# A change to a kernel

A Trainium2 kernel in raw Bass. Each change is traced through the code before it is run; then its result is given, and at the end why.

## The inputs

From the reference program:

~~~python
D_MODEL = 1024
BATCH = 1
SEQ = 512
DEPTH = 1
FOX_HEADS = 8
FOX_HEAD_DIM = 64
FOX_WIDTH = FOX_HEADS * FOX_HEAD_DIM
DIFF_HEADS = 4
DIFF_QK_DIM = 64
DIFF_V_DIM = 2 * DIFF_QK_DIM
DIFF_WIDTH = DIFF_HEADS * DIFF_V_DIM
BRANCH_WIDTH = 512
N_BRANCHES = 2
BLOCK_Q = 128
ROPE_THETA = 10000.0
NORM_EPS = 1e-6
SUBLN_EPS = 1e-5
SPLIT_SIZES = [
    FOX_WIDTH,
    FOX_WIDTH,
    FOX_WIDTH,
    FOX_HEADS,
    FOX_WIDTH,
    DIFF_HEADS * 2 * DIFF_QK_DIM,
    DIFF_HEADS * 2 * DIFF_QK_DIM,
    DIFF_WIDTH,
    DIFF_WIDTH,
    N_BRANCHES * D_MODEL,
]
N_IN = sum(SPLIT_SIZES)
SPLIT_POINTS = [int(v) for v in np.cumsum(SPLIT_SIZES)[:-1]]
MEM_LEN = 256
A_HEADS = 8
A_HEAD_DIM = 64
A_WIDTH = A_HEADS * A_HEAD_DIM
MOBA_BLOCK = 256
MOBA_TOPK = 3
Q_BLOCK = 128
G_HEADS = 4
G_WIDTH = D_MODEL - A_WIDTH
G_HEAD_V = G_WIDTH // G_HEADS
G_KEY_WIDTH = G_WIDTH // 2
G_HEAD_K = G_KEY_WIDTH // G_HEADS
G_GATE_RANK = 16
G_GATE_NORM = 16.0
G_CHUNK = 64
X_HEADS = 4
def setup_inputs(seed=0):
    out = dict(first_inputs(seed))
    for name, value in second_inputs(seed + 1).items():
        if name != "x":
            out[name + "_2"] = value
    return out
def setup_inputs(seed=0):
    import zlib
    import numpy as np
    out = dict(_drawn_inputs(seed))
    spreads = {}
    factors = {'b_gate_2': 3.925,
     'g_norm_2': 4.151,
     'norm_xattn_2': 8.0,
     'norm_mem_2': 8.0,
     'norm_mlp_2': 6.568}
    for name, (base, spread) in spreads.items():
        noise = np.random.default_rng([zlib.crc32(name.encode()), seed]).standard_normal(out[name].shape)
        drawn = base * np.exp(spread * noise) if base else spread * noise
        out[name] = __import__('jax').numpy.asarray(drawn.astype(out[name].dtype))
    for name, factor in factors.items():
        out[name] = (out[name] * factor).astype(out[name].dtype)
    return out
~~~

## The kernel

This version passes the check below. Parts that the changes do not touch are left out, as marked.

~~~python
from contextlib import ExitStack
import math
import numpy as np
import concourse.bass as bass
from concourse import mybir
F32 = mybir.dt.float32
F32R = mybir.dt.float32r
BF16 = mybir.dt.bfloat16
I32 = mybir.dt.int32
ALU = mybir.AluOpType
ACT = mybir.ActivationFunctionType
AX = mybir.AxisListType.X
# ... lines 13 to 124 left out
FILLING = {"fox": [("qa", 2, 0, 4, 2), ("ka", 2, 8, 4, 2), ("za", 0, 16, 5, 4)],
# ... lines 126 to 143 left out
    at = filling_at(attention, m)
# ... lines 145 to 168 left out
def make_plan():
# ... lines 170 to 174 left out
    p.attention("fox_pv", "AD", 32, 1, "fox")
# ... lines 176 to 212 left out
S0 = {"fox": 0, "diff": 32, "moba": 64, "x": 96}
R0 = {"norm1": 0, "fox": 8, "diff": 40, "mix": 56, "moba": 64, "mem": 96, "nx": 100, "x": 108, "nmlp": 124}
H0 = {"norm1": 0, "mix": 4, "mem": 8, "nx": 10, "nmlp": 14}
Q0 = {"norm1": 0, "mix": 4, "mem": 8, "nx": 10, "nmlp": 14, "final": 18}
V0 = {"fox": 0, "diff": 32, "moba": 48, "x": 80}
# ... lines 218 to 239 left out
def two_blocks_kernel(nc, a, out):
# ... lines 241 to 254 left out
    with ExitStack() as ctx:
# ... lines 256 to 268 left out
        def sem(name):
            return ctx.enter_context(nc.semaphore(name))
# ... lines 271 to 273 left out
        B = {}
# ... lines 275 to 279 left out
        B |= region(
            [("q_st", act8, F32R), ("k_hh", act8, F32R), ("k_l", act8, F32R),
# ... lines 282 to 304 left out
            [("pad_t", [P, 2 * T], F32), ("t_lo", [P, 4, T], F32R)],
            [("g_a", [P, 4, PT_COLS], F32), ("g_kd", [P, 2, T], F32), ("pad_k", [P, P_COLS - 2 * T], F32),
             ("g_kx", [P, 2, 3, P], F32)],
            [("s_sq", [P, 4, PT_COLS], F32R)],
            [("pad_q", [P, 4 * PT_COLS + P_COLS], F32), ("q_one", [P, 2, T], F32R)],
            [("pad_b", [P, 4 * PT_COLS + P_COLS], F32), ("bias_a", [P, 9 * 256], F32R)],
            [("h_m2", [P, 2, D], F32), ("gain2", [P, 2, D], F32), ("junk2", [P, D], BF16),
             ("mem_lo", [P, KT, MEM], F32R), ("xpt_hi", [P, 2 * T], F32R), ("xpt_lo", [P, 2 * T], F32R),
             ("xp", [P, NT, MEM], F32)],
            [("pad_n", [P, 4608], F32), ("h_m3", [P, 2, D], F32)],
            [("wd_a", [P, 2, HALF], F32), ("u2", [P, 2, T], F32), ("u3", [P, 2, T], F32),
             ("wd_b", [P, 6, HALF], F32)])
        B |= region(
            [("y_0", [P, NT, T], F32), ("y_1", [P, NT, T], F32)],
            [("gain", [P, 2, D], F32), ("junk", [P, D], BF16), ("junk_y", [P, T], BF16), ("lam_v", [P, 4, HD], F32)],
            [("x_res", [P, NT, D], F32)])
        ident = sb("ident", [P, P], F32)
        flip = sb("flip", [P, P], F32R)
        ones = sb("ones", [P, P], F32)
        ones_r = sb("ones_r", [P, P], F32R)
        bias_c = sb("bias_c", [P, 256], F32R)
        ident_b = sb("ident_b", [P, P], BF16)
        future_b = sb("future_b", [P, P], BF16)
        c_row = sb("c_row", [P, T], F32R)
        b_forget = sb("b_forget", [P, 1], F32)
        g_subln = sb("g_subln", [P, 1], F32)
        b_gate = sb("b_gate", [P, 2], F32)
        g_gain = sb("g_gain", [P, 1], F32)
        rp_table = sb("rp_table", [P, 8], F32)
        lam_d = sb("lam_d", [P, 2], F32)
        lam_e = sb("lam_e", [P, 2], F32)
        neg_lam = sb("neg_lam", [P, 1], F32)
        minus_half = sb("minus_half", [P, 1], F32)
        eps_n = sb("eps_n", [P, 2], F32)
        act_one = sb("act_one", [P, 1], F32)
        sumsq = sb("sumsq", [P, 26, 2], F32)
        var = sb("var", [P, 26], F32)
        rstd = sb("rstd", [P, 26], F32)
        neg_max = sb("neg_max", [P, 112], F32)
        denom = sb("denom", [P, 112], F32)
        rden = sb("rden", [P, 112], F32)
        g_tail = sb("g_tail", [P, 2, NT], F32)
        lin = ctx.enter_context(nc.psum_tensor("lin", [P, 4, T], F32))
        sc = ctx.enter_context(nc.psum_tensor("sc", [P, 2, T], F32))
        tr = ctx.enter_context(nc.psum_tensor("tr", [P, 2, T], F32))
        w_loaded = [sem(f"w_loaded{i}") for i in range(2)]
        w_slot_free = sem("w_slot_free")
        w_hi_s = sem("w_hi_s")
        w_lo_s = sem("w_lo_s")
        ones_made = sem("ones_made")
        gain_rows = sem("gain_rows")
        gain_spread = sem("gain_spread")
        lin_step = sem("lin_step")
        act_evac = sem("act_evac")
        dve_evac = sem("dve_evac")
        consts_made = sem("consts_made")
        small_in = sem("small_in")
        x_in_s = [sem(f"x_in{t}") for t in range(NT)]
        sq_done = sem("sq_done")
        var_done = sem("var_done")
        rstd_done = sem("rstd_done")
        h_ready = sem("h_ready")
        tr_done = sem("tr_done")
        tr_hi = sem("tr_hi")
        tr_lo = sem("tr_lo")
        s_done = sem("s_done")
        s_max = sem("s_max")
        s_exp = sem("s_exp")
        s_rec = sem("s_rec")
        s_norm = sem("s_norm")
        pd_done = sem("pd_done")
        y_norm = sem("y_norm")
        dve_self = sem("dve_self")
        act_self = sem("act_self")
        pool_self = sem("pool_self")
        small_in2 = sem("small_in2")
        gain_in = [sem(f"gain_in{i}") for i in range(6)]
        lam_exp = sem("lam_exp")
        lam_ready = sem("lam_ready")
        lam_times = sem("lam_times")
# ... lines 385 to 390 stand in the diff
        k_empty = sem("k_empty")
        k_twice = sem("k_twice")
        za_silu = sem("za_silu")
        zb_silu = sem("zb_silu")
        ya_gated = sem("ya_gated")
        yb_gated = sem("yb_gated")
        rope_in = sem("rope_in")
        rot_mul = sem("rot_mul")
        rope_done = sem("rope_done")
        rope_hi = sem("rope_hi")
        rope_lo = sem("rope_lo")
        sq_t = sem("sq_t")
        sq_lo = sem("sq_lo")
        sum_t = sem("sum_t")
        sums_read = sem("sums_read")
        root_done = sem("root_done")
        cross_done = sem("cross_done")
        cross_read = sem("cross_read")
        level_done = sem("level_done")
        level_read = sem("level_read")
        pv_done = sem("pv_done")
        pv_read = sem("pv_read")
        y_hi_s = sem("y_hi_s")
        y_lo_s = sem("y_lo_s")
        mg_sum = sem("mg_sum")
        mg_hi = sem("mg_hi")
        mg_lo = sem("mg_lo")
        x_again = [sem(f"x_again{t}") for t in range(NT)]
        post_var = sem("post_var")
        post_root = sem("post_root")
        x1_ready = sem("x1_ready")
        x1_parked = sem("x1_parked")
        x1_back = [sem(f"x1_back{t}") for t in range(NT)]
        gla_in = sem("gla_in")
        gla_const = sem("gla_const")
        beta_ready = sem("beta_ready")
        beta_out = sem("beta_out")
        bias_in = sem("bias_in")
        gla_ln = sem("gla_ln")
        gd_done = sem("gd_done")
        ge_done = sem("ge_done")
        gz_done = sem("gz_done")
        mem_in_s = sem("mem_in_s")
        u_hi_s = sem("u_hi_s")
        u_lo_s = sem("u_lo_s")
        wd_loaded = [sem(f"wd_loaded{i}") for i in range(8)]
        t1_made = sem("t1_made")
        t2_made = [sem(f"t2_made{i}") for i in range(2)]
        t3_made = [sem(f"t3_made{i}") for i in range(2)]
        t4_made = [sem(f"t4_made{i}") for i in range(2)]
        u_square = sem("u_square")
        s_made = sem("s_made")
        m1_copied = sem("m1_copied")
        down_read = sem("down_read")
        gain_copied = sem("gain_copied")
        partial_added = sem("partial_added")
        final_ready = sem("final_ready")
        out_done = sem("out_done")
        def as_f32(ap):
            return ap.bitcast(F32)
        def blocks(buf, slot, i):
            base = buf[:, slot, P * i:P * i + P]
            return bass.AP(base.tensor, base.offset, [list(base.ap[0]), [PT_STRIDE, i + 1], [1, P]])
        def diagonal(buf, slot):
            return buf[:, slot, :].rearrange("p (a b) -> p a b", b=P)[:, 0:13:4, :]
        def queries(place, h):
            return B["qk2"][:, h // 2, 0, h % 2, :] if place == 2 else B["q_st"][:, h, :]
        def keys(place, h):
            return B["qk2"][:, h // 2, 1, h % 2, :] if place == 2 else B["k_hh"][:, h, :]
        def keys_rest(place, h):
            return B["qk2"][:, h // 2, 2, h % 2, :] if place == 2 else B["k_l"][:, h, :]
        def values_of(name):
            return B["v_hl2" if name == "va2" else "v_hl"]
        def place_of(name):
            return 2 if name in ("qa2", "ka2") else 0
        def x_probs(part, h):
            if h % 2 == 0:
                return B["xpt_" + part][:, :].rearrange("p (j q) -> p j q", j=2)
            return B["xq_" + part][:, 0:2, :]
        def y_split(n):
# ... lines 471 to 508 left out
        def raw_ready(engine, u, off=None):
            r = RAW[u]
            engine.wait_ge(w_loaded[r % 2], 16 * (r // 2 + 1) + (off or HERE).half * 8)
        def split_done(engine, u, off=HERE):
            engine.wait_ge(w_lo_s, u + 1 + off.half)
        def slot_free(engine, u, off=None):
# ... lines 515 to 526 left out
        def down_step(it, n, part=1):
# ... lines 528 to 542 left out
        def _(sp):
# ... lines 544 to 574 left out
            for u in range(U["out1"][0], U["mlp"][0]):
# ... lines 576 to 584 left out
                elif u == U["kx"][0]:
                    sp.wait_ge(s_done, S0["moba"] + 32)
# ... lines 587 to 621 left out
                    continue
                cols = slice(0, T) if n == 3 else slice(0, D)
                sp.wait_ge(final_ready, n + 1)
                sp.dma_start(x_out[:, t, cols], B["x_res"][:, t, cols]).then_inc(out_done, 16)
            sp.wait_ge(out_done, 16 * (NT + 1))
            sp.wait_ge(x1_parked, 16 * NT)
            sp.wait_ge(beta_out, 32)
        @block.gpsimd
        def _(pool):
            own = [0]
            def link(ins):
                own[0] += 1
                ins.then_inc(pool_self, 1)
                pool.wait_ge(pool_self, own[0])
            def root(n):
                pool.wait_ge(var_done, n + 1)
                pool.tensor_tensor(rstd[:, n:n + 1], var[:, n:n + 1], minus_half[:, :], ALU.pow)\
                    .then_inc(rstd_done, 1)
            def normalise(v, s, p):
                pool.wait_ge(s_rec, v + 1)
                pool.tensor_scalar(p, p, rden[:, s:s + 1], 1.0, ALU.mult, ALU.mult).then_inc(s_norm, 1)
            pool.memset(ones[:, :], 1.0).then_inc(ones_made, 1)
            pool.wait_ge(ones_made, 1)
            for buf, value in ((ident[:, :], 0.0), (as_f32(ones_r[:, :]), 1.0), (as_f32(flip[:, :]), 0.0), (ident_b[:, :], 0.0),
                               (future_b[:, :], 0.0), (minus_half[:, :], -0.5),
                               (eps_n[:, 0:1], SUBLN_EPS), (eps_n[:, 1:2], EPS)):
                link(pool.memset(buf, value))
            for buf, sign, base in ((ident[:, :], -1, 0), (flip[:, :], 1, 1 - P), (ident_b[:, :], -1, 0)):
                link(pool.affine_select(out=buf, in_=as_f32(buf) if buf.dtype == F32R else buf, compare_op=ALU.not_equal, fill=1.0,
                                        base=base, pattern=[[sign, P]], channel_multiplier=1))
            pool.affine_select(out=future_b[:, :], in_=future_b[:, :], compare_op=ALU.is_ge, fill=FAR, base=0,
                               pattern=[[-1, P]], channel_multiplier=1).then_inc(consts_made, 1)
            for t in range(NT):
                root(N0["norm1"] + t)
            emptied = [0]
            def empty_rows(place, heads):
                for h in heads:
                    other = 64 - 64 * (h % 2)
                    pool.memset(as_f32(keys_rest(place, h)[other:other + 64]), 0.0).then_inc(k_empty, 1)
                    emptied[0] += 1
                    pool.wait_ge(k_empty, emptied[0])
            pool.wait_ge(rstd_done, N0["norm1"] + 4)
            for n in range(2):
                pool.memset(as_f32(B["q_one"][64 - 64 * n:128 - 64 * n, n, :]), 1.0).then_inc(q_ones, 1)
                pool.wait_ge(q_ones, n + 1)
            empty_rows(0, range(8))
            def queries_with_ones(h):
                rows = slice(64 * (h % 2), 64 * (h % 2) + 64)
                pool.wait_ge(act_evac, AN[G["qa"][h // 2]])
                if h >= 2:
                    pool.wait_ge(s_done, S0["fox"] + 4 * (h - 1))
                pool.tensor_copy(B["q_one"][rows, h % 2, :], queries(0, h)[rows]).then_inc(q_copied, 1)
                pool.wait_ge(q_copied, h + 1)
            def keys_twice(n, c):
                for head in range(2):
                    own, other = 64 * head, 64 - 64 * head
                    k = keys(n, 2 * c + head)
                    pool.tensor_copy(k[other:other + 64], k[own:own + 64]).then_inc(k_twice, 1)
                    pool.wait_ge(k_twice, 8 * n + 2 * c + head + 1)
            def keys_of(name, n, c):
                pool.wait_ge(act_evac, AN[G[name][c]])
                keys_twice(n, c)
            def causal_norm(name, keys, place, behind, after_tile=lambda m: None):
                for m in range(32):
                    i, n = m % 4, P * (m % 4 + 1)
                    normalise(V0[name] + m, S0[name] + m, B["p0"][:, P_OFF[i]:P_OFF[i] + n])
                    if m in behind:
                        pool.wait_ge(s_norm, V0[name] + m + 1)
                        keys_of(keys, place, 2 + behind.index(m))
                    after_tile(m)
            for h in range(2):
                queries_with_ones(h)
            pool.wait_ge(c_ready, 1)
            for h in range(8):
                other = 64 - 64 * (h % 2)
                pool.dma_start(keys_rest(0, h)[other:other + 2], c_row[h:h + 33:32, :]).then_inc(c_spread, 16)
            for c in range(2):
                keys_of("ka", 0, c)
            def next_queries(m):
                if m % 4 == 3 and m // 4 + 2 < 8:
# ... lines 702 to 707 stand in the diff
                    pool.wait_ge(rope_in, 32)
                t_b = B["t_b"][:, c % 2, :]
                pool.tensor_tensor(t_b, t_b, B["rope_s"][:, :], ALU.mult).then_inc(rot_mul, 1)
                pool.wait_ge(rot_mul, c + 1)
                if c >= 6:
                    pool.wait_ge(rope_hi, c - 1)
                    keys_twice(1, c - 6)
            for c in range(2, 4):
                pool.wait_ge(rope_hi, c + 5)
                keys_twice(1, c)
            for w in range(16):
                i, n, s = w % 4, P * (w % 4 + 1), S0["diff"] + 2 * w
                pool.wait_ge(s_rec, V0["diff"] + w + 1)
                pool.tensor_scalar(rden[:, s + 1:s + 2], rden[:, s + 1:s + 2], neg_lam[:, :], 1.0, ALU.mult, ALU.mult)\
                    .then_inc(lam_times, 1)
                normalise(V0["diff"] + w, s, B["p0"][:, P_OFF[i]:P_OFF[i] + n])
            pool.wait_ge(y_lo_s, 8)
            pool.dma_start(B["gain"][:, 0, :], row("g_post")).then_inc(gain_in[1], 16)
            pool.dma_start(B["gain"][:, 1, :], row("norm_mix_2")).then_inc(gain_in[2], 16)
            for pair in range(2):
                for t in (2 * pair, 2 * pair + 1):
                    r = N0["post"] + t
                    pool.wait_ge(post_var, t + 1)
                    pool.tensor_tensor(rstd[:, r:r + 1], var[:, r:r + 1], minus_half[:, :], ALU.pow)\
                        .then_inc(post_root, 1)
                for t in (2 * pair, 2 * pair + 1):
                    root(N0["mix"] + t)
            pool.wait_ge(lin_step, ST[G["out1"][7]])
            link(pool.memset(B["g_keep"][:, :], 1.0))
            link(pool.memset(B["g_keep"][:, 0:T:P], 0.0))
            pool.wait_ge(x1_parked, 16 * NT)
            pool.wait_ge(tr_done, R0["mix"] + 8)
            for h in range(4):
                ins = pool.memset(diagonal(B["g_a"], h), 0.0)
            ins.then_inc(gla_const, 1)
            pool.wait_ge(gd_done, 2)
            pool.wait_ge(beta_out, 32)
            empty_rows(2, range(4))
            for c in range(2):
                keys_of("ka2", 2, c)
            pool.wait_ge(pv_done, 4)
            empty_rows(2, range(4, 8))
            causal_norm("moba", "ka2", 2, (12, 21))
            for t in range(2):
                root(N0["mem"] + t)
            for t in range(NT):
                root(N0["nx"] + t)
            for m in range(16):
                normalise(V0["x"] + m, S0["x"] + m, B["xp"][:, m % 4, :])
            for t in range(NT):
                root(N0["nmlp"] + t)
            for it in range(FF_CHUNKS):
                for part in range(2):
                    pool.wait_ge(t1_made, 2 * it + part + 1)
                    pool.wait_ge(wd_loaded[2 * B22 + part], 16 * (it + 1))
                    pool.dma_start(wd(B12, part), wd(B22, part), accum_op=ALU.add).then_inc(t3_made[part], 16)
                for part in range(2):
                    pool.wait_ge(t3_made[part], 16 * (it + 1))
                    split_done(pool, down_half(it, 0, part))
                    pool.dma_start(wd(B11, part), wd(B12, part), accum_op=ALU.add).then_inc(t2_made[part], 16)
                for part in range(2):
                    pool.wait_ge(t2_made[part], 16 * (it + 1))
                    split_done(pool, down_half(it, 2, part))
                    pool.dma_start(wd(B21, part), wd(B11, part), accum_op=ALU.add).then_inc(t4_made[part], 16)
            for n in range(NT):
                root(N0["final"] + n)
        @block.tensor
        def _(pe):
            def bank(g, cols=T):
                return lin[:, g % 4, 0:cols]
            def claim(g, off=HERE):
                k = g - 4
                if k < 0:
                    return
                if "D" in K_[k]:
                    pe.wait_ge(dve_evac, DN[k] + off.dve)
                else:
                    pe.wait_ge(act_evac, AN[k] + off.act)
            def three(o, lh, ll, rh, rl, start, stop):
                pe.matmul(o, lh, rh, start=start, stop=False)
# ... lines 788 to 941 left out
            def stacked_scores(s, place, h, i, extra=None, q_rest=None):
# ... lines 943 to 951 left out
                pe.matmul(o, q, keys_rest(place, h)[:, 0:n], start=False, stop=True).then_inc(s_done, 1)
# ... lines 953 to 1002 left out
                            x_value_quarter(at.group)
                        else:
                            t_product(phase, n0 + at.group, KT * at.part // span, KT * (at.part + 1) // span, hh, hl)
                    if values_head(m) is not None:
                        values(values_head(m))
            pe.wait_ge(ones_made, 1)
            for n in range(WARM):
                pe.matmul(lin[:, 3, 0:P], ones[:, :], ones[:, :], start=True, stop=True)
            pe.wait_ge(gain_in[0], 16)
            pe.wait_ge(gain_rows, 1)
            for j in range(2):
                mm = pe.matmul(sc[:, j, :], ones[0:97, :], B["gain"][0:97, 0, T * j:T * j + T], start=True, stop=True)
            mm.then_inc(gain_spread, 1)
            pe.wait_ge(consts_made, 1)
            hh, hl = B["h_hi"], B["h_lo"]
            for n in range(2 * WARM):
                pe.matmul(lin[:, 3, 0:P], ident_b[:, :], future_b[:, :], start=True, stop=True)
            for t in range(2):
                turn_tile("norm1", t, B["x_m"][:, t, :])
            def value_block(t, q, lo_last=True):
                u, g = U["va"][q], G["va"][0]
                wh, wl = slots(u, 2)
                o, c = bank(g + t), slice(P * t, P * t + P)
                if q == 0:
                    claim(g + t)
                    if t >= 2:
                        pe.wait_ge(tr_lo, norm1_lo((1, 0), (1, 1)))
                pe.wait_ge(w_hi_s, u + 1)
                pe.wait_ge(tr_hi, R0["norm1"] + 2 * t + q // 2 + 1)
                for k in range(2):
                    pe.matmul(o, hh[:, 2 * q + k, c], wh[:, k, :], start=(q == 0 and k == 0), stop=False)
                def by_rest_of_w(last):
                    split_done(pe, u)
                    for k in range(2):
                        mm = pe.matmul(o, hh[:, 2 * q + k, c], wl[:, k, :], start=False, stop=(last and q == 3 and k == 1))
                    return mm
                def by_rest_of_h(last):
                    pe.wait_ge(tr_lo, norm1_lo((t, q // 2)))
                    for k in range(2):
                        mm = pe.matmul(o, hl[:, 2 * q + k, c], wh[:, k, :], start=False, stop=(last and q == 3 and k == 1))
                    return mm
                if lo_last:
                    by_rest_of_w(False)
                    mm = by_rest_of_h(True)
                else:
                    by_rest_of_h(False)
                    mm = by_rest_of_w(True)
                if q == 3 or t == 3:
                    mm.then_inc(lin_step, 1)
            for t in range(2):
                value_block(t, 0)
            for t in range(2):
                value_block(t, 1, lo_last=False)
            turn_tile("norm1", 2, B["x_m"][:, 2, :])
            value_block(2, 0)
            turn_tile("norm1", 3, B["x_m"][:, 3, :])
            value_block(2, 1)
            for q in range(2):
                value_block(3, q)
            for pair in range(2):
                for q in range(2, 4):
                    for t in (2 * pair, 2 * pair + 1):
                        value_block(t, q)
            few_features("fa", hh, hl, (0, 1))
            for name in ("qa", "ka"):
                t_groups(name, 0, 2, hh, hl)
            pe.wait_ge(q_ones, 2)
            pe.wait_ge(k_empty, 8)
            pe.wait_ge(c_spread, 16 * 8)
            def fox_scores(m):
                h, i = m // 4, m % 4
                if i == 0:
                    heads_ready("qa", "ka", h, 0)
                    pe.wait_ge(q_copied, h + 1)
                stacked_scores(S0["fox"] + m, 0, h, i, lambda o, n: mask(o, i), B["q_one"][:, h % 2, P * i:P * i + P])
            def fox_turn(m):
                pe.wait_ge(s_norm, V0["fox"] + m + 1)
                turn_probs(R0["fox"] + m, lambda j: p_tile(m % 4, j), m % 4 + 1)
            attention("fox", 32, fox_scores, fox_turn,
                      lambda h: stacked_values(G["fox_pv"][h], G["va"][3], R0["fox"] + 4 * h + 4, h, values_of("va")))
# ... lines 1083 to 1088 stand in the diff
                    pe.wait_ge(rope_lo, 5 + h)
                    pe.wait_ge(k_twice, 8 + 2 * h + 2)
                for m in range(2):
                    stacked_scores(S0["diff"] + 2 * w + m, 1, 2 * h + m, i, lambda o, n: mask(o, i))
            def diff_turn(w):
                pe.wait_ge(pd_done, w + 1)
                turn_probs(R0["diff"] + w, lambda j: p_tile(w % 4, j), w % 4 + 1)
            def diff_values(h):
                g = G["diff_pv"][h]
                claim(g)
                if h == 0:
                    pe.wait_ge(dve_evac, DN[G["vb"][3]])
                pe.wait_ge(tr_lo, R0["diff"] + 4 * h + 4)
                for j in range(NT):
                    c = slice(T * j, T * j + T - P * j)
                    v = B["v_hl"][:, j, :]
                    mm = three(lin[:, g % 4, P * j:T], v[:, P * h:P * h + P], v[:, T + P * h:T + P * h + P],
                               B["pt_hi"][:, h % 2, c], B["pt_lo"][:, h % 2, c], j == 0, j == NT - 1)
                mm.then_inc(lin_step, 1)
            attention("diff", 16, diff_scores, diff_turn, diff_values)
            t_groups("zb", 3, 4, hh, hl)
            pe.wait_ge(s_exp, S0["diff"] + 32)
            pe.wait_ge(tr_lo, R0["diff"] + 16)
            for h in range(4):
                head_sum(h, B["t_hi"][:, h, :], B["t_lo"][:, h, :], 0)
            with pe.Fori(0, 2) as it:
                off = gate_offsets(it)
                for c in range(2):
                    for n in range(4):
                        gate_group(U["gates"][6 * c + n], G["gates"][8 * c + n], n if c == 0 else None, off)
                    for n in range(2):
                        branch_half(U["gates"][6 * c + 4 + n], G["gates"][8 * c + 4 + 2 * n], off)
            m_quarters("out1", 0, 0, B["m_hi"], B["m_lo"], ready=lambda kh: pe.wait_ge(mg_lo, 4 * kh + 4))
            def first_tiles(q):
                if 1 <= q < 3:
                    turn_tile("mix", q - 1, B["y_m"][:, q - 1, :])
            m_pairs("out1", 4, 4, B["m_hi"], B["m_lo"], first_tiles)
            start_on_half("mix", lambda t: B["y_m"][:, t, :], [("glr", 0), ("qg", 0), ("qg", 1), ("kg", 0)], (2, 3))
            pe.wait_ge(dve_evac, DN[G["glr"][0]])
            pe.wait_ge(gla_in, 48)
            for dt in range(2):
                g = G["gup"][dt]
                claim(g)
                pe.matmul(bank(g), B["g_up"][0:16, P * dt:P * dt + P], B["g_lr"][0:16, :], start=True, stop=True)\
                    .then_inc(lin_step, 1)
            g = G["bias"][0]
            claim(g)
            pe.wait_ge(small_in, 16 * 5)
            pe.matmul(lin[0:8, g % 4, 0:BIAS_COLS], rp_table[0:32, :], B["one_hot"][0:32, :], start=True, stop=True)\
                .then_inc(lin_step, 1)
            t_groups("kg", 1, 2, hh, hl)
            m_quarters("vg", 0, 0, hh, hl)
            def cross_scores(pair, part):
                for n in (4 * pair + 2 * part, 4 * pair + 2 * part + 1):
                    if n >= 4:
                        pe.wait_ge(cross_read, n - 3)
                for c, i in enumerate(((1, 2, 3), (2, 3, 3))[part]):
                    for h in range(2):
                        rows = slice(HD * h, HD * h + HD)
                        kd, kx = B["g_kd"][rows, pair, :], B["g_kx"][rows, pair]
                        own = [kd[:, P * j:P * j + P] for j in range(3)]
                        key = ((own[0], kx[:, 0], kx[:, 1]), (own[1], kx[:, 2], own[2]))[part][c]
                        mm = pe.matmul(sum_bank(2 * part + h)[:, P * c:P * c + P], key,
                                       B["g_qe"][rows, pair, P * i:P * i + P], start=True, stop=True)
                        if c == 2:
                            mm.then_inc(cross_done, 1)
            def level_products(lev):
                if lev < len(LEVELS):
                    pe.wait_ge(gz_done, lev + 2)
                for pair in range(2):
                    heads = (2 * pair, 2 * pair + 1)
                    for h in heads:
                        if lev == 0:
                            pe.wait_ge(cross_read, 5 + h)
                        else:
                            pe.wait_ge(level_read, 4 * (lev - 1) + h + 1)
                    for t in range(NT):
                        c = slice(P * t, P * t + P)
                        for h in heads:
                            rows = slice(HD * (h % 2), HD * (h % 2) + HD)
# ... lines 1169 to 1207 left out
            def moba_scores(m):
# ... lines 1209 to 1216 left out
                stacked_scores(S0["moba"] + m, 2, h, i, extra)
            def moba_turn(m):
                pe.wait_ge(s_norm, V0["moba"] + m + 1)
# ... lines 1220 to 1237 left out
            def x_scores(m):
                h, i = m // 4, m % 4
                s = S0["x"] + m
# ... lines 1241 to 1248 left out
                mm.then_inc(s_done, 1)
            def x_turn(m):
                pe.wait_ge(s_norm, V0["x"] + m + 1)
# ... lines 1252 to 1269 left out
            def mlp_down(it):
                for n, product in enumerate(DOWN):
                    pe.wait_ge(u_lo_s, UP_SPLITS * it + product.splits)
                    if n == 0:
                        if it == 0:
                            pe.wait_ge(s_exp, S0["x"] + 16)
# ... lines 1276 to 1319 left out
        def _(act):
# ... lines 1321 to 1468 left out
            def causal_exps(name, r0):
                def f(m):
# ... lines 1471 to 1473 left out
                    exponentials(S0[name] + m, B["p0"][:, P_OFF[i]:P_OFF[i] + n], n)
# ... lines 1475 to 1495 left out
            def fox_hi(m):
                probs_hi(R0["fox"] + m, m, G["fox_pv"])
# ... lines 1498 to 1512 left out
            attention("fox", 32, fox_hi, causal_exps("fox", R0["fox"]),
# ... lines 1514 to 1525 left out
            for c in range(8):
# ... lines 1527 to 1530 left out
                for quarter in range(4):
                    rows = slice(32 * quarter, 32 * quarter + 32)
                    other = 32 * (quarter ^ 1)
                    ins = act.activation(B["t_b"][rows, c % 2, :], lin[other:other + 32, g % 4, :], ACT.Copy)
# ... lines 1535 to 1544 left out
            def diff_exps(w):
# ... lines 1546 to 1548 left out
                for m, buf in enumerate((B["p0"], B["px"])):
                    exponentials(S0["diff"] + 2 * w + m, buf[:, P_OFF[i]:P_OFF[i] + n], n)
# ... lines 1551 to 1626 left out
            def bias_rows_out():
                act.wait_ge(beta_ready, 1)
                act.dma_start(bias_dram[0:8, :], as_f32(B["beta_hi"][0:8, :])).then_inc(beta_out, 16)
                act.dma_start(bias_dram[8:16, :], as_f32(B["beta_lo"][0:8, :])).then_inc(beta_out, 16)
            def bias_tiles_in():
                act.wait_ge(beta_out, 32)
                with nc.allow_non_contiguous_dma(reason="overlapping rows: entry (p, c) is distance entry 1 + p + c"):
                    first = 0
                    for place in bias_places:
                        n = place.shape[1] // 256
                        src = bass.AP(bias_dram.tensor, first * BIAS_COLS + 1, [[1, P], [BIAS_COLS, n], [1, 256]])
                        act.dma_start(as_f32(place).rearrange("p (h c) -> p h c", h=n), src).then_inc(bias_in, 16)
# ... lines 1639 to 1781 left out
            def x_exps(m):
                if m >= 4:
                    act.wait_ge(tr_done, R0["x"] + m - 3)
                exponentials(S0["x"] + m, B["xp"][:, m % 4, :], MEM)
            def x_hi(m):
# ... lines 1787 to 1790 left out
                if h == 1:
                    act.wait_ge(s_done, S0["x"] + 4)
# ... lines 1793 to 1903 left out
        def _(dve):
# ... lines 1905 to 1940 left out
            def turned_half_lo(name, t, half, hi, lo):
# ... lines 1942 to 1944 left out
                dve.tensor_tensor(lo[:, k, c], turned_bank(r).rearrange("p (b c) -> p b c", b=4),
                                  as_f32(hi[:, k, c]), ALU.subtract).then_inc(tr_lo, 1)
# ... lines 1947 to 1949 left out
            def lo_part(out, x, hi, scale=1.0):
                if scale == 1.0:
                    return dve.tensor_tensor(out, x, as_f32(hi), ALU.subtract)
                return dve.scalar_tensor_tensor(out, x, scale, as_f32(hi), ALU.mult, ALU.subtract)
# ... lines 1954 to 1968 left out
            def row_max(s, n):
                dve.wait_ge(s_done, s + 1)
# ... lines 1971 to 1974 left out
            def probs_lo(r, m):
                h, i = m // 4, m % 4
                dve.wait_ge(tr_hi, r + 1)
                dve.tensor_tensor(blocks(B["pt_lo"], h % 2, i),
                                  tr[:, r % 2, 0:P * (i + 1)].rearrange("p (j c) -> p j c", c=P),
                                  as_f32(blocks(B["pt_hi"], h % 2, i)), ALU.subtract).then_inc(tr_lo, 1)
# ... lines 1981 to 2008 left out
            def causal_max(name):
                return lambda m: row_max(S0[name] + m, P * (m % 4 + 1))
# ... lines 2011 to 2013 left out
            def values_lo(name, tiles=range(NT)):
                for t in tiles:
# ... lines 2016 to 2018 left out
                    dve.tensor_tensor(v[:, :, 1, :], bank(g).rearrange("p (h d) -> p h d", h=8),
                                      as_f32(v[:, :, 0, :]), ALU.subtract).then_inc(dve_evac, 1)
# ... lines 2021 to 2096 left out
            dve.scalar_tensor_tensor(c_row[32:40, :], fc, -1.0, as_f32(c_row[0:8, :]), ALU.mult, ALU.subtract)\
# ... lines 2098 to 2105 left out
            def fox_lo(m):
                probs_lo(R0["fox"] + m, m)
# ... lines 2108 to 2117 left out
            attention("fox", 32, causal_max("fox"), fox_lo,
                      lambda m: invert(S0["fox"] + m), stacked_out("fox_pv", fox_tmp), fox_fill, lambda end: 3,
# ... lines 2120 to 2153 left out
            def diff_max(w):
                for m in range(2):
                    row_max(S0["diff"] + 2 * w + m, P * (w % 4 + 1))
            def diff_invert(w):
                s = S0["diff"] + 2 * w
                dve.wait_ge(s_exp, s + 2)
                dve.reciprocal(rden[:, s:s + 2], denom[:, s:s + 2]).then_inc(s_rec, 1)
            def difference(w):
                i, s = w % 4, S0["diff"] + 2 * w
                c = slice(P_OFF[i], P_OFF[i] + P * (i + 1))
                dve.wait_ge(lam_times, w + 1)
                dve.wait_ge(s_norm, V0["diff"] + w + 1)
# ... lines 2166 to 2196 left out
            with dve.Fori(0, 2) as it:
                off = gate_offsets(it)
                for c in range(2):
                    for n in range(4):
                        next_lo("gates", 6 * c + n, off)
                    for n in range(2):
# ... lines 2203 to 2213 left out
                        dve.tensor_tensor(B["m_lo"][:, tile, :], B["t_c"][:, n:n + 1, :],
                                          as_f32(B["m_hi"][:, tile, :]), ALU.subtract).then_inc(mg_lo, 1)
# ... lines 2216 to 2399 left out
            def moba_invert(m):
                invert(S0["moba"] + m)
# ... lines 2402 to 2491 left out
            def x_lo(m):
# ... lines 2493 to 2495 left out
                dve.tensor_tensor(lo, tr[:, r % 2, 0:MEM].rearrange("p (j c) -> p j c", j=2), as_f32(hi),
# ... lines 2497 to 2516 left out
            attention("x", 16, lambda m: row_max(S0["x"] + m, MEM), x_lo, lambda m: invert(S0["x"] + m), x_out_lo,
# ... lines 2518 to 2691 left out
~~~

## The check

Each version is built for the chip and then run in the instruction-level simulator with its race detector on. The run must end, and the outputs must be finite and agree with the reference within bounds. A version can fail by a data race, a semaphore race, a deadlock, NaN or inf, wrong values, a read of memory that it has not written, or a refusal by the build. The simulator fills memory that was never written with NaN and refuses most reads of bytes that still belong to an earlier tile.

## Change 1, to the kernel above

~~~diff
--- before.py
+++ after.py
@@ -385,6 +385,7 @@
         fa_ln = sem("fa_ln")
         c_ready = sem("c_ready")
         c_spread = sem("c_spread")
+        c_cleared = sem("c_cleared")
         q_ones = sem("q_ones")
         q_copied = sem("q_copied")
         rg_silu = sem("rg_silu")
@@ -702,6 +703,12 @@
                     pool.wait_ge(s_norm, V0["fox"] + m + 1)
                     queries_with_ones(m // 4 + 2)
             causal_norm("fox", "ka", 0, (12, 16), next_queries)
+            pool.wait_ge(s_norm, V0["fox"] + 32)
+            pool.wait_ge(s_done, S0["fox"] + 32)
+            for n in range(2):
+                other = 64 - 64 * n
+                pool.memset(as_f32(B["k_l"][other:other + 2, n:8:2, :]), 0.0).then_inc(c_cleared, 1)
+                pool.wait_ge(c_cleared, n + 1)
             for c in range(8):
                 pool.wait_ge(act_evac, AN[G["qb"][0] + c])
                 if c == 0:
@@ -1083,6 +1090,7 @@
             for name in ("qb", "kb"):
                 t_groups(name, 0, 4, hh, hl)
             m_quarters("vb", 0, 0, hh, hl)
+            pe.wait_ge(c_cleared, 2)
             def diff_scores(w):
                 h, i = w // 4, w % 4
                 if i == 0:
~~~

### Trace

1. The diff, hunk by hunk.
- Hunk 1 declares one semaphore, `c_cleared`.
- Hunk 2, GpSimd, after `causal_norm("fox", ...)`: waits `s_norm >= V0["fox"] + 32` and `s_done >= S0["fox"] + 32`, then two memsets of `k_l[other:other + 2, n:8:2, :]` as F32, each incrementing and awaiting `c_cleared`.
- Hunk 3, TensorE: `pe.wait_ge(c_cleared, 2)` before the diff attention.

2. Bytes the memsets touch. n=0 gives other=64: partitions 64-65, heads 0, 2, 4, 6. n=1 gives other=0: partitions 0-1, heads 1, 3, 5, 7. The spreading DMA writes `keys_rest(0, h)[other:other + 2]` with `other = 64 - 64 * (h % 2)`: h=0 partition 64, h=1 partition 0, h=4 partition 64, h=7 partition 0. The two sets coincide exactly. Head 7 is the highest index, inside the 8 heads that `empty_rows(0, range(8))` addresses.

3. Operand legality. The target is SBUF, which GpSimd may write. Dim 0 steps one row, the start partitions are 0 and 64, and the later dims step two heads along the same partition, then unit step. The view is F32 through `as_f32`, and head offsets are whole 4-byte elements. The Trainium skill, "SBUF — State Buffer", warns that a later step of a whole tensor row runs off along the partition; two heads of eight stay inside the row.

4. Semaphore count. Printed declarations come to a little over a hundred, the lists included; the chip has 256. One more fits.

5. Can the new GpSimd waits be met? `V0["fox"]` and `S0["fox"]` are 0, so both need 32. `normalise` increments `s_norm` on GpSimd for m=0 (1), m=16 (17), m=31 (32), all ahead of the wait. Its last call waits `s_rec >= 32`, which follows the scores of tile 31. `s_done` reaches 32 on the `keys_rest` matmul of `fox_scores(31)`, inside `attention("fox", ...)`, before TensorE's new wait. Neither depends on `c_cleared`.

6. Could those waits be met by a different increment? `s_norm` 33 comes from a later GpSimd instruction in the diff loop, behind the wait. `s_done` 33 comes from `diff_scores(0)`, now behind `c_cleared >= 2`. Each value 32 has one source.

7. Write after read on `k_l`. The readers in fox are `pe.matmul(o, q, keys_rest(place, h)[:, 0:n], ...).then_inc(s_done, 1)`, s=0 for head 0 up to s=31 for head 7. The Trainium skill, "PSUM — Partial Sum Buffer", states that matmuls start and complete in program order, and the increment sits on the matmul itself. `s_done >= 32` therefore covers every fox read. Lines 943 to 951 of `stacked_scores` are left out.

8. Write after write. Earlier writers of these rows are `empty_rows` (each awaited on `k_empty`) and the eight DMAs on `c_spread`. GpSimd never waits on `c_spread`; is the DMA ordered before the memset? TensorE runs `pe.wait_ge(c_spread, 16 * 8)`, the full 128, before any fox score, and GpSimd waits for the 32nd score. The chain c_spread, score matmul, `s_done` orders them.

9. Neighbours on GpSimd. Before: `normalise` on `p0`, finished by the `s_norm` wait. Between the memsets: `c_cleared >= 1`, then `>= 2`. After: the `t_b` multiply and `keys_twice(1, ...)`, which touch `t_b` and `k_hh`. The self-waits supply the ordering that consecutive Pool instructions lack between cores.

10. Concurrent writers during the memsets. The low part of the diff keys, signalled by `rope_lo`, is written in left-out lines. Does it meet rows 64-65 of even heads? `keys(place, h)` and `keys_rest(place, h)` with place 1 map to the same `k_hh` and `k_l`. `keys_twice(1, c)` fills the other half of `k_hh` only, and no `empty_rows` call exists for place 1, so the printed code takes the other half of `k_l` from the fox-phase zeros. Its partition range in the rope writer is not printed. Printed ordering: `rot_mul` increments come after the memsets on GpSimd, which puts the rotation products behind `c_cleared >= 2`.

11. Values. `diff_scores` reads `keys_rest(1, 2*h+m)` over all 128 partitions after `c_cleared >= 2`. The two rows change from `c_row` entries to 0.0, matching the other 62 rows of that half. A zero row adds nothing to the score. Fox has finished with those entries by step 7, and moba uses `qk2`.

12. Cycle through TensorE's wait. GpSimd needs only fox progress to reach both increments. The qb groups that its next loop awaits through `act_evac` are issued by `t_groups` before `pe.wait_ge(c_cleared, 2)`. The semaphore ends at 2 and both lines lie outside the `Fori` loop, so no cycle forms.

13. Weighing. No fault follows from the printed lines. The riskiest new access is the memset over rows last written by the `c_spread` DMAs and read by the fox scores; `pool.wait_ge(s_done, S0["fox"] + 32)` closes it, and `pe.wait_ge(c_cleared, 2)` closes the later read. The residual doubt is the unprinted rope writer of step 10. The version is expected to pass.

Verdict before the run: it passes the check (chance of passing: 88 in 100).

### Result

The version passed the check. It also gave the right result on a Trainium2 chip.

## Why change 1 passed

A near version failed with a data race:

~~~text
RaceCondition: Serialization hazard (Pool instruction with Q7 core 4 writing SBUF partitions 64-79 then Pool instruction with Q7 core 0 writing SBUF partitions 64-79): the earlier instruction is Pool instruction #88 and engine Pool is only synchronized with Pool instructions through #85 when the current instruction issues; two Q7 cores both reading, or both writing, the same 16 SBUF partitions at the same time can corrupt data and hang the Pool engine (seen on trn2 hardware). Make the Pool engine wait for the earlier instruction's completion before it issues the current one.
Earlier instruction:
[cut]
~~~

From that version to this one:

~~~diff
--- before.py
+++ after.py
@@ -704,4 +704,5 @@
                     queries_with_ones(m // 4 + 2)
             causal_norm("fox", "ka", 0, (12, 16), next_queries)
+            pool.wait_ge(s_norm, V0["fox"] + 32)
             pool.wait_ge(s_done, S0["fox"] + 32)
             for n in range(2):
~~~

The weak place is the first new memset: n=0, `k_l` partitions 64-65. It directly follows `causal_norm("fox", ...)`, whose last `normalise` (m=31) writes `p0` on all 128 partitions and is not awaited inside the loop. `pool.wait_ge(s_norm, V0["fox"] + 32)` holds GpSimd until that write completes.

The near version lacks only that line. Its message has core 4 and then core 0 writing partitions 64-79, with Pool synchronized through #85 and #88 still open. Likely #88 is `normalise` for m=31 and the current instruction is the memset. The `s_done >= 32` wait counts TensorE scores, so it does not cover that write.

The deciding rule comes from the message: two Q7 cores must not write the same 16 partitions at once. The rule is stated per partition group, not per byte. The Trainium skill, "GPSIMD Engine Reference", agrees that consecutive Pool instructions are no barrier between cores.

Inside `causal_norm` the passing kernel guards the partition-64 copies of `keys_of` the same way: `pool.wait_ge(s_norm, V0[name] + m + 1)` stands before `keys_of`. The near version on a chip: not run.

The trace in hindsight. Step 9 decided it: `normalise` "finished by the `s_norm` wait", with self-waits supplying the order between cores. It did not spell out the hazard of two cores on partitions 64-79.

Step 13 named the `s_done` wait as closing the riskiest access. The failing run points at the `s_norm` wait; removing `s_done` was not run.

Steps 7 and 10 rested on left-out lines (`stacked_scores`, the rope writer). Step 11's "matching the other 62 rows" was a guess built on step 10, and it left open why the earlier version passed without the clearing. The pass settles that the detector found no race with the rope writer and that the values stay within bounds.

To carry over. When a GpSimd write is added on a partition range that does not start at 0, check that GpSimd knows the Pool instructions before it that write those partitions, even in another buffer, to be complete: by a wait on their completion semaphore or on something ordered after it, or by an explicit drain. A wait on another engine's semaphore may not reach the last of them.
